# A change to a kernel

A Trainium2 kernel in raw Bass. Each change is traced through the code before it is run; then its result is given, and at the end why.

## The inputs

From the reference program:

~~~python
D_MODEL = 1024
BATCH = 1
SEQ = 256
DEPTH = 2
N_A_LAYERS = DEPTH // 2
N_B_LAYERS = DEPTH - N_A_LAYERS
N_DENSE = (DEPTH + 1) // 2
N_MOE = DEPTH // 2
D_RNN = D_MODEL
RNN_BLOCKS = 8
RNN_BLOCK_W = D_RNN // RNN_BLOCKS
CONV_W = 4
LRU_C = 8.0
HEAD_DIM = 64
N_Q_HEADS = D_MODEL // HEAD_DIM
N_KV_HEADS = 4
GROUP = N_Q_HEADS // N_KV_HEADS
WINDOW = 128
BLOCK = 128
ROPE_THETA = 10000.0
D_FF = 3 * D_MODEL
N_EXPERTS = 8
TOP_K = 2
D_FF_EXPERT = 7 * D_MODEL // 2
EPS = 1e-6
F32 = jnp.float32
kernel_name = "hybrid_rglru_yoco_swa_sink_moe"
~~~

The reference program's inputs, by name, type and shape:

~~~text
x: float32 [1, 256, 1024]
c: float32 [1, 1024]
positions: int32 [1, 256]
ada_w: float32 [2, 1024, 6144]
ada_b: float32 [2, 6144]
mix_norm: float32 [2, 1024]
ffn_norm: float32 [2, 1024]
a_w_in: float32 [1, 1024, 2048]
a_conv_w: float32 [1, 4, 1024]
a_conv_b: float32 [1, 1024]
a_gx_w: float32 [1, 8, 128, 128]
a_gx_b: float32 [1, 1024]
a_ga_w: float32 [1, 8, 128, 128]
a_ga_b: float32 [1, 1024]
a_lambda: float32 [1, 1024]
a_w_out: float32 [1, 1024, 1024]
kv_norm: float32 [1024]
kv_ada_w: float32 [1024, 2048]
kv_ada_b: float32 [2048]
w_kv: float32 [1024, 512]
k_norm: float32 [64]
b_w_q: float32 [1, 1024, 1024]
b_q_norm: float32 [1, 64]
b_sinks: float32 [1, 16]
b_w_o: float32 [1, 1024, 1024]
f_w_gu: float32 [1, 1024, 6144]
f_w_down: float32 [1, 3072, 1024]
m_router: float32 [1, 1024, 8]
m_w_gu: float32 [1, 8, 1024, 7168]
m_w_down: float32 [1, 8, 3584, 1024]
~~~

## The kernel

This version passes the check below. Parts that the changes do not touch are left out, as marked.

~~~python
import math
from contextlib import ExitStack
import concourse.bass as bass
from concourse import mybir
F32 = mybir.dt.float32
I32 = mybir.dt.int32
F32R = mybir.dt.float32r
BF16 = mybir.dt.bfloat16
ALU = mybir.AluOpType
ACT = mybir.ActivationFunctionType
AX = mybir.AxisListType
P = 128
D = 1024
SEQ = 256
KC = D // P
NB = SEQ // P
D_FF = 3 * D
FE = 7 * D // 2
E = 8
# ... lines 20 to 24 left out
CAP = 96
NBLK = -(-SEQ // CAP)
# ... lines 27 to 30 left out
UC = 512
PAIRS_DENSE = D_FF // (2 * P)
TB = 32
TBLKS = CAP // TB
# ... lines 35 to 40 stand in the diff
    def __init__(self, sem):
        self.sem, self.n = sem, 0
    def up(self, ins):
        ins.then_inc(self.sem, 1)
        self.n += 1
def build(nc, x, c, positions, inv_freq, ada_w, ada_b, mix_norm, ffn_norm, a_w_in, a_conv_w, a_conv_b,
          a_gx_w, a_gx_b, a_ga_w, a_ga_b, a_lambda, a_w_out, kv_norm, kv_ada_w, kv_ada_b, w_kv,
          k_norm, b_w_q, b_q_norm, b_sinks, b_w_o, f_w_gu, f_w_down, m_router, m_w_gu, m_w_down, out):
    ctx = ExitStack()
    with ctx:
        def sb(name, shape, dt=F32):
            return ctx.enter_context(nc.sbuf_tensor(name, shape, dt))
        def sem(name):
            return ctx.enter_context(nc.semaphore(name))
# ... lines 55 to 69 left out
        before = sb("before", [P, P], BF16)
        ones_b = sb("ones_b", [P, P], BF16)
        mask = sb("mask", [P, 3 * P])
        iota = sb("iota", [P, NBLK * CAP])
# ... lines 74 to 94 left out
        rt = sb("rt", [P, 12, NB, E + 1])
        rts = sb("rts", [P, 8, NB])
        cnt_i = sb("cnt_i", [P, E + 1], I32)
        lst = sb("lst", [CAP, E])
        lst_i = sb("lst_i", [CAP, E], I32)
        tg = sb("tg", [P, NB, E, 2])
        rank = sb("rank", [P, 3, NB, E])
        tok_i = sb("tok_i", [P, NB, E], I32)
# ... lines 103 to 106 left out
        with ExitStack() as region:
            def shared(name, shape, dt=F32):
                return region.enter_context(nc.sbuf_tensor(name, shape, dt))
            H = shared("H", [P, KC, SEQ])
            G = shared("G", [P, KC, SEQ])
            B = shared("B", [P, KC, SEQ])
# ... lines 113 to 128 left out
        with ExitStack() as region:
            xe = shared("xe", [P, 2, KC, CAP])
            sg = shared("sg", [P, 3 * SW // 4])
            hs = shared("hs", [P, 3 * SW // 4])
            hT = shared("hT", [P, 2, KC, CAP])
            hT_tail = shared("hT_tail", [P, 4, CAP])
            up_tail = shared("up_tail", [CAP, 256])
            y = shared("y", [P, D])
            xg = shared("xg", [P, D])
            pick = shared("pick", [P, NB, E, CAP])
# ... lines 139 to 159 left out
        row_ms, row_rms, row_rstd = mx[:, 0, :], mx[:, 1, :], mx[:, 2, :]
        g2row = xT[:, 0:4, :].rearrange("p k n -> p (k n)")
        orow = xT[:, 4:8, :].rearrange("p k n -> p (k n)")
        sel = mask[:, 0:NB * CAP].rearrange("p (b n) -> p b n", b=NB)
# ... lines 164 to 169 stand in the diff
        CB = P
        CB_FFN, CB_KVN, CB_CONVW, CB_CONVB, CB_GXB, CB_GAB, CB_LAM, CB_C = (
            CB, CB + 16, CB + 24, CB + 56, CB + 64, CB + 72, CB + 80, CB + 88)
        NB_ROWS = 96
# ... lines 174 to 240 left out
        pT_evac = sem("pT_evac")
        pv_mm = sem("pv_mm")
        o_evac = sem("o_evac")
        o_full = sem("o_full")
# ... lines 245 to 250 stand in the diff
        router_w = sem("router_w")
        shift_mm = sem("shift_mm")
        xsq_done = sem("xsq_done")
        ms_ready = sem("ms_ready")
# ... lines 255 to 258 left out
        rank_ready = sem("rank_ready")
# ... lines 260 to 271 left out
        xg_in = sem("xg_in")
        xe_turned = sem("xe_turned")
        xe_scaled = sem("xe_scaled")
        y_moved = sem("y_moved")
        y_ready = sem("y_ready")
        y_plain = sem("y_plain")
        y_added = sem("y_added")
# ... lines 279 to 284 left out
        unit_used = sem("unit_used")
        silu_ready = sem("silu_ready")
        up_moved = sem("up_moved")
        hs_ready = sem("hs_ready")
        hT_ready = sem("hT_ready")
# ... lines 290 to 296 left out
        def moe_part(gu, down, kind, t, h, j):
            side = lambda s: s[:, :].rearrange("p (k n) -> p k n", k=4)[:, 2 * j:2 * j + 2, :]
            if kind == "d":
                r0 = SW * t + 4 * P * h + 2 * P * j
                return [(side, down[r0:r0 + 2 * P, :].rearrange("(i p) n -> p i n", p=P))]
            rows_of = gu.rearrange("(k p) n -> p k n", p=P)[:, 4 * h + 2 * j:4 * h + 2 * j + 2, :]
            if t < SUPERS - 1:
                c0 = SW * t + (FE if kind == "u" else 0)
                return [(side, rows_of[:, :, c0:c0 + SW])]
            return [(lambda s: side(s)[:, :, 0:512], rows_of[:, :, SW * t:FE]),
                    (lambda s: side(s)[:, :, 512:1024], rows_of[:, :, FE + SW * t:2 * FE])]
        def cols_of(w, c0):
            src = w.rearrange("(k p) n -> p k n", p=P)[:, :, c0:c0 + UC]
# ... lines 310 to 425 left out
        def parts_of(kind, t):
            return 2 if (kind, t) == ("g", SUPERS - 1) else 1
        half_at, halves_in = [], [0] * SLOTS
# ... lines 429 to 434 stand in the diff
            job_at.append(per_job[i % RING])
        def slot_free(n, j):
            if n < SLOTS:
                return last_use[U0 + n - RING] if n < 5 else (pv_mm, NH // 2) if n == 5 else last_use[U0 + n - SLOTS]
            return unit_used, 2 * (n - SLOTS) + j + 1
        acc_tasks = 6
        ACC_FREE_AT = {T: T // 2 + 1 for T in range(6)}
        def after(eng, sem, v):
            if not isinstance(v, int) or v > 0:
                eng.wait_ge(sem, v)
# ... lines 445 to 463 left out
        def moe_raw(slot):
            return moe_ring[slot][:, :].rearrange("p (k n) -> p k n", k=4)
        late_bank = lambda v: bank[0 if v == 26 else 7]
# ... lines 467 to 472 stand in the diff
        stat_bank = lambda q: bank[6 if q == 1 else 4]
        ada_bank = lambda v: bank[2 + v % 2]
        row_bank = lambda v: bank[6 + v % 2]
        score_bank = lambda j: bank[2 + j]
        xrow_bank = lambda n, half: bank[((3, 1), (4, 5))[n][half]]
        pos_bank = bank[0][:, 4 * E:7 * E]
# ... lines 479 to 485 stand in the diff
                (pb_rows, 16, kv_norm), (pb_rows, 24, a_conv_w[0].rearrange("l n -> (l n)")),
                (pb_rows, 56, a_conv_b[0]), (pb_rows, 64, a_gx_b[0]), (pb_rows, 72, a_ga_b[0]),
                (pb_rows, 80, a_lambda[0])]
        ROWS_ON_SP = 5
        block = ctx.enter_context(nc.Block())
        @block.sync
        def _(sp):
            sp.dma_start(xin[:, 0:NB, :], x[0].rearrange("(b p) n -> p b n", p=P)).then_inc(x_in, 16)
            for dst, r, src in rows[:ROWS_ON_SP]:
                v = src.rearrange("(r n) -> r n", n=P)
                sp.dma_start(dst[r:r + v.shape[0], :], v).then_inc(par_in, 16)
            for u, parts in enumerate(units):
                s = full_at[u][0]
                if u >= RING:
                    sp.wait_ge(*last_use[u - RING])
                for dst, src in parts:
                    sp.dma_start(dst(ring[s]), src).then_inc(ring_full[s], 16)
                if u == RING - 1:
                    with nc.allow_non_contiguous_dma(reason="256 positions, one per partition"):
                        sp.dma_start(pos_i[:, :], positions[0].rearrange("(b p) -> p b", p=P)).then_inc(misc_in, 16)
                    sp.dma_start(inv_bc[:, :], inv_freq.to_broadcast([P, HD // 2])).then_inc(misc_in, 16)
                    sp.dma_start(kg[:, :], k_norm[None, :].to_broadcast([P, HD])).then_inc(misc_in, 16)
# ... lines 508 to 517 stand in the diff
                gu = m_w_gu[0][bass.ds(e, 1)].rearrange("o r n -> (o r) n")
                down = m_w_down[0][bass.ds(e, 1)].rearrange("o r n -> (o r) n")
                for i, (kind, _, t, h) in enumerate(job_units):
                    for half in range(2):
                        sp.wait_ge(unit_used, j * (2 * UNITS) + (2 * (i - RING) + half + 1))
                        for dst, src in moe_part(gu, down, kind, t, h, half):
                            sp.dma_start(dst(moe_ring[i % RING]), src).then_inc(half_full[i % RING][half], 16)
                for n in range(NB):
                    rows_n = out[0][n * P:(n + 1) * P, :]
                    if n:
                        sp.wait_ge(orow_out, j * 32 + (16 * n - 32 * E))
                    sp.dma_start(orow[:, :], rows_n).then_inc(orow_in, 16)
                    sp.wait_ge(orow_done, j * 4 + (2 * n + 2 - 4 * E))
                    sp.dma_start(rows_n, orow[:, :]).then_inc(orow_out, 16)
            sp.wait_ge(cnt_ready, 1)
            more_jobs(sp, job)
        @block.gpsimd
        def _(pool):
            made = Signal(consts)
            def do(ins):
                made.up(ins)
                pool.wait_ge(consts, made.n)
# ... lines 540 to 548 left out
            do(nc.gpsimd.tensor_copy(before[:, :], sums[:, :]))
            do(nc.gpsimd.tensor_copy(ones_b[:, :], ones[:, :]))
            do(nc.gpsimd.memset(mask[:, :], 0.0))
            for i, (sign, op) in enumerate(((1, ALU.is_ge), (-1, ALU.is_gt), (1, ALU.is_ge))):
                m = mask[:, i * P:(i + 1) * P]
                do(nc.gpsimd.affine_select(out=m, in_=m, compare_op=op, fill=NEG, base=0,
                                           pattern=[[-sign, P]], channel_multiplier=sign))
            do(nc.gpsimd.iota(iota_i[:, :], pattern=[[1, NBLK * CAP]], base=0, channel_multiplier=0))
# ... lines 557 to 583 stand in the diff
            gather(1)
            for e in range(E):
                scatter(e)
                if e + 2 < E:
                    gather(e + 2)
            pool.wait_ge(y_added, 16 * E)
        @block.scalar
        def _(act):
            step = Signal(act_step)
            def then(ins, signal=None):
                s = signal or step
                s.up(ins)
                act.wait_ge(s.sem, s.n)
            for dst, r, src in rows[ROWS_ON_SP:]:
                v = src.rearrange("(r n) -> r n", n=P)
                act.dma_start(dst[r:r + v.shape[0], :], v).then_inc(par_in, 16)
            act.wait_ge(consts, CONSTS)
# ... lines 601 to 645 left out
            def ada_copy(v):
# ... lines 647 to 649 left out
                nc.scalar.activation(sums[:, :], bank[2 + v % 2][:, 0:P], ACT.Copy).then_inc(ada_rowed, 1)
# ... lines 651 to 692 left out
            def dense_hi(n):
                t, part = dense_steps[n]
                if part == 0 or (part == 4 and t % 2 == 0):
                    slot, at = full_at[name_of[("gu", t) if part == 0 else ("down", t // 2)]]
                    act.wait_ge(ring_full[slot], at)
# ... lines 698 to 701 left out
                nc.scalar.activation(dhi[:, n % WB, :], dense_raw(t, part), ACT.Copy).then_inc(dhi_ready, 1)
# ... lines 703 to 705 left out
            for k in range(KC):
                act.wait_ge(fx_ready, k + 1)
                nc.scalar.activation(fh[:, k, :], A[:, k, :], ACT.Copy).then_inc(fh_ready, 1)
            for n, (t, part) in enumerate(dense_steps):
# ... lines 710 to 715 left out
                if (part == 0 and t) or (m == PAIRS_DENSE - 1 and part == 4):
                    act.wait_ge(dense_used, dense_steps.index((m, 3)) + 1)
                    after(act, gl_ready, m)
                    for i in range(2):
                        nc.scalar.activation(silu[:, i, :], bank[i][:, 0:SEQ], ACT.Silu).then_inc(silu_done, 1)
                if (part == 1 and t) or (m == PAIRS_DENSE - 1 and part == 4):
                    act.wait_ge(hid_done, m + 1)
                    nc.scalar.activation(gh[:, m % 2, :, :], silu[:, :, :], ACT.Copy).then_inc(gh_ready, 1)
# ... lines 724 to 747 left out
            def copy_T(T):
                act.wait_ge(qk_tp, T + 1)
                dst = kT if T < 2 else B
# ... lines 751 to 780 left out
            for p in range(NH // 2):
                if p + 1 < NH // 2:
                    exps(p + 1)
                if p == 1:
                    for at, v in enumerate((27, 26)):
                        act.wait_ge(late_mm, at + 1)
                        nc.scalar.activation(late_acc[:, v - 26, :], late_bank(v)[:, :], ACT.Copy).then_inc(late_done, 1)
# ... lines 788 to 795 left out
            for half in range(2):
                act.wait_ge(xrow_tp, half + 1)
# ... lines 798 to 808 left out
            act.dma_start(h_rows.ap().rearrange("(b p) n -> p b n", p=P), htok[:, :, :]).then_inc(h_stored, 16)
            for n in range(NB):
                row = (y, xg)[n]
                for half in (1, 0):
                    nc.scalar.activation(row[:, 512 * half:512 * half + 512], xrow_bank(n, half)[:, :],
                                         ACT.Copy).then_inc(xrow_done, 1)
# ... lines 815 to 817 left out
            then(nc.scalar.activation(rts[:, 4, :], rts[:, 3, :], ACT.Exp), Signal(rt_a))
            def take(first):
                for i in range(2):
                    act.wait_ge(xg_mm, first + i)
                    for k in range(4 * i, 4 * i + 4):
                        ins = nc.scalar.activation(xe[:, 0, k, :], bank[6 + i][:, (k % 4) * CAP:(k % 4 + 1) * CAP],
                                                   ACT.Identity, scale=aff[:, 32 + k:33 + k], bias=mod[:, 88 + k:89 + k])
# ... lines 825 to 836 stand in the diff
                if t < SUPERS - 1:
                    nc.scalar.activation(sg[:, :], gate_banks[:, 0:768], ACT.Silu).then_inc(silu_ready, 1)
                else:
                    nc.scalar.activation(sg[0:CAP, 0:512], gate_banks[0:CAP, 0:512], ACT.Silu).then_inc(silu_ready, 1)
                    for b in range(TBLKS):
                        nc.scalar.activation(up_tail[TB * b:TB * b + TB, :], gate_banks[96:128, 256 * b:256 * b + 256],
                                             ACT.Copy).then_inc(up_moved, 1)
            def last_quarter(b, signal):
                return nc.scalar.activation(y[TB * b:TB * b + TB, 768:1024], y_banks[96:128, 256 * b:256 * b + 256],
                                            ACT.Copy).then_inc(signal, 1)
            def y_out(e):
                act.wait_ge(unit_used, 2 * used_up_to(moe_units, "d", e, SUPERS - 1))
                if e:
# ... lines 850 to 855 stand in the diff
            for n, (kind, e, t, h) in enumerate(moe_units):
                q = SUPERS * e + t
                if h < halves(kind, t) - 1:
                    if kind == "g" and t == 1 and e:
# ... lines 860 to 866 stand in the diff
                    g2_bias()
            y_out(E - 1)
            def job(j, e, blk=0):
                take(j * 2 + (3 - 2 * E))
                for n, (kind, _, t, h) in enumerate(job_units):
                    if h < halves(kind, t) - 1:
                        continue
                    if kind == "g":
                        silu_of(t, j * SUPERS + t, j * UNITS + (n + 1))
                act.wait_ge(unit_used, j * (2 * UNITS) + 2 * UNITS)
                nc.scalar.activation(y[0:CAP, 0:768], y_banks[0:CAP, 0:768], ACT.Copy).then_inc(y_plain, 1)
# ... lines 878 to 880 left out
                nc.scalar.activation(selT, bank[7][0:CAP, 0:SEQ], ACT.Copy).then_inc(selT_ready, 1)
            act.wait_ge(cnt_ready, 1)
            more_jobs(act, job)
        @block.vector
        def _(dve):
            step = Signal(dve_step)
            v_ = nc.vector
            def then(ins, signal=None):
                s = signal or step
                s.up(ins)
                dve.wait_ge(s.sem, s.n)
# ... lines 892 to 908 left out
            def ada_chunk(v, k):
                slot, at = full_at[name_of[("ada", v)]]
                w = ring[slot][:, 0:KC * UC].rearrange("p (k n) -> p k n", k=KC)[:, k, :]
                if k == 0:
                    if v >= 4:
                        dve.wait_ge(ada_mm, v - 3)
                    dve.wait_ge(ring_full[slot], at)
# ... lines 916 to 984 left out
            def conv(k):
                half = side_bank(k // 2)[:, SEQ * (k % 2):SEQ * (k % 2) + SEQ]
# ... lines 987 to 1054 left out
            for i in range(4):
                for k in (2 * i, 2 * i + 1):
                    v_.tensor_scalar(A[:, k, :], A[:, k, :], aff[:, 8 + k:9 + k], mod[:, 24 + k:25 + k],
                                     ALU.mult, ALU.add).then_inc(fx_ready, 1)
# ... lines 1059 to 1063 left out
            for n, (t, part) in enumerate(dense_steps):
# ... lines 1065 to 1069 left out
                if (part == 0 and t) or (m == PAIRS_DENSE - 1 and part == 4):
                    for i in range(2):
                        dve.wait_ge(silu_done, 2 * m + i + 1)
                        ins = v_.tensor_tensor(silu[:, i, :], silu[:, i, :], bank[i][:, SEQ:2 * SEQ], ALU.mult)
                    ins.then_inc(hid_done, 1)
# ... lines 1075 to 1096 left out
            for cos_, sin_, gain in ((cosq, sinq, qg), (cos2, sin2, kg)):
                of = lambda lo: gain[:, None, lo:lo + 32].to_broadcast([P, NB, 32])
# ... lines 1099 to 1107 left out
            def qk(T):
# ... lines 1109 to 1125 left out
                ins = v_.tensor_tensor(q_, ps, cs, ALU.mult)
                ins.then_inc(acc_free[a % 2], 1)
# ... lines 1128 to 1146 left out
            def scores(p):
# ... lines 1148 to 1151 left out
                for j in range(2):
                    h = 2 * p + j
                    for c0, c1, i in ((0, P, 0), (P, 3 * P, 1)):
                        ins = v_.tensor_tensor_reduce(out=Pb[p % 3][:, j, c0:c1], in0=score_bank(j)[:, c0:c1],
# ... lines 1156 to 1161 left out
            def probs(p):
# ... lines 1163 to 1166 left out
                for c0, c1, i in ((0, P, 0), (P, 3 * P, 1)):
                    ins = v_.tensor_tensor(Pb[p % 3][:, :, c0:c1], Pb[p % 3][:, :, c0:c1],
# ... lines 1169 to 1201 left out
            for r in range(2):
                lg, oh = R(3 * r), R(3 * r + 2)
                then(v_.tensor_reduce(col(r), lg, AX.X, ALU.max))
                then(v_.tensor_tensor(R(1), lg, bc(r), ALU.is_equal))
                then(v_.scalar_tensor_tensor(out=R(1), in0=R(1), scalar=-64.0, in1=idx, op0=ALU.mult, op1=ALU.add))
                then(v_.tensor_reduce(col(2), R(1), AX.X, ALU.min))
                then(v_.tensor_tensor(oh, R(1), bc(2), ALU.is_equal))
                if r == 0:
                    then(v_.scalar_tensor_tensor(out=R(3), in0=oh, scalar=-3e38, in1=lg, op0=ALU.mult, op1=ALU.add))
            then(v_.tensor_tensor(mskb[:, :].rearrange("p (b e) -> p b e", b=NB), R(2), R(5), ALU.add),
                 Signal(mask_ready))
            then(v_.tensor_tensor(msk, R(2), R(5), ALU.add))
# ... lines 1214 to 1224 stand in the diff
                then(v_.tensor_tensor(col(6), col(5), col(4), ALU.mult))
                then(v_.tensor_tensor(R(6), R(2), bc(5), ALU.mult))
                then(v_.tensor_tensor(R(7), R(5), bc(6), ALU.mult))
                then(v_.tensor_tensor(gates, R(6), R(7), ALU.add))
            def select(g, e, blk):
                after(dve, xg_mm, g * 2)
                for n in range(NB):
                    ins = v_.tensor_scalar(sel[:, n, :], iota[:, blk * CAP:(blk + 1) * CAP],
                                           rt[:, 10, n, bass.ds(e, 1)], rt[:, 11, n, bass.ds(e, 1)],
                                           ALU.is_equal, ALU.mult)
                ins.then_inc(sel_ready, 1)
            def product(q, u_end):
                dve.wait_ge(unit_used, u_end * 2)
# ... lines 1238 to 1243 stand in the diff
                    quad = hT[32 * g:32 * g + 32, t % 2, :, :]
                    for j in range(TBLKS):
                        v_.transpose(quad[:, 0:6, TB * j:TB * j + TB],
                                     hs[TB * j:TB * j + TB, :].rearrange("p (c g s) -> p c g s", g=4, s=32)[:, :, g, :])
                    ins = v_.transpose(quad[:, 6:8, :].rearrange("p c (j s) -> p j c s", s=TB),
                                       hs[TB * TBLKS:, :].rearrange("p (j c g s) -> p j c g s", j=TBLKS, g=4, s=32)
                                       [:, :, :, g, :])
                ins.then_inc(hT_ready, 1)
            def turn_tail(q):
                dve.wait_ge(hs_ready, q + 1)
                for g in range(4):
                    for j in range(TBLKS):
                        ins = v_.transpose(hT_tail[32 * g:32 * g + 32, :, TB * j:TB * j + TB],
                                           hs[TB * j:TB * j + TB, 0:512].rearrange("p (c g s) -> p c g s", g=4, s=32)
                                           [:, :, g, :])
                ins.then_inc(hT_ready, 1)
# ... lines 1260 to 1266 stand in the diff
                ins.then_inc(xe_turned, 1)
            def product_tail(q, moved):
                dve.wait_ge(silu_ready, q + 1)
                dve.wait_ge(hT_ready, q)
                v_.tensor_tensor(hs[0:CAP, 0:256], sg[0:CAP, 0:256], gate_banks[0:CAP, 512:768], ALU.mult)
                dve.wait_ge(up_moved, moved)
                v_.tensor_tensor(hs[0:CAP, 256:512], sg[0:CAP, 256:512], up_tail[:, :], ALU.mult).then_inc(hs_ready, 1)
            def lists_out():
                dve.wait_ge(lists_mm, 1)
                got = bank[7][:, 0:2 * E].rearrange("p (e w) -> p e w", w=2)
                then(v_.tensor_copy(lst_i[:, :], got[0:CAP, :, 0]))
                then(v_.tensor_copy(lst[:, :], got[0:CAP, :, 1]), Signal(lists_ready))
            def g2_out():
                dve.wait_ge(g2_mm, 1)
                dve.wait_ge(g2_bias_in, 16)
                for i in range(2):
                    half = g2row[:, 512 * i:512 * i + 512]
                    v_.scalar_tensor_tensor(out=half, in0=bank[6 + i][:, :], scalar=1.0, in1=half,
# ... lines 1285 to 1297 stand in the diff
                    dve.wait_ge(y_added, 16 * e)
# ... lines 1299 to 1321 stand in the diff
                    g2_out()
                elif kind == "d" and t == SUPERS - 1:
                    y_scale(e)
            def job(j, e, blk=0):
                select(j + (1 - E), e, blk)
                for b in range(NB):
                    ins = v_.tensor_scalar(selg[:, b, :], iota[:, blk * CAP:(blk + 1) * CAP],
                                           rt[:, 10, b, bass.ds(e, 1)], rt[:, 9, b, bass.ds(e, 1)],
                                           ALU.is_equal, ALU.mult)
                ins.then_inc(selg_ready, 1)
                for n, (kind, _, t, h) in enumerate(job_units):
                    if kind == "u" and h == 1:
# ... lines 1334 to 1340 stand in the diff
                    for i in range(2):
                        dve.wait_ge(back_mm, j * 4 + (2 * n + i + 1 - 4 * E))
                        half = slice(512 * i, 512 * i + 512)
                        then_x(v_.tensor_tensor(back, bank[(2, 3, 6, 7)[2 * n + i]][:, :], g2row[:, half], ALU.mult),
                               j * 4 + (2 * n + i + 1 - 4 * E))
                        v_.tensor_tensor(orow[:, half], orow[:, half], back, ALU.add).then_inc(orow_done, 1)
                        dve.wait_ge(orow_done, j * 4 + (2 * n + i + 1 - 4 * E))
                dve.wait_ge(orow_out, j * 32 + (32 - 32 * E))
            def then_x(ins, at):
                ins.then_inc(orow_mul, 1)
                dve.wait_ge(orow_mul, at)
            more_jobs(dve, job)
        @block.tensor
        def _(pe):
            mm = nc.tensor.matmul
# ... lines 1356 to 1361 left out
            pe.wait_ge(consts, CONSTS)
# ... lines 1363 to 1373 left out
            def arrived(name):
                s, at = full_at[name_of[name]]
                pe.wait_ge(ring_full[s], at)
# ... lines 1377 to 1461 left out
            def gates(k):
# ... lines 1463 to 1516 left out
            for n, (t, part) in enumerate(dense_steps):
# ... lines 1518 to 1522 left out
                if part < 4:
                    for a in range(2):
# ... lines 1525 to 1527 left out
                        for c in range(4):
                            half, i = c // 2, c % 2
# ... lines 1530 to 1558 left out
            def to_T(T):
# ... lines 1560 to 1562 left out
                for i in range(4):
                    src = (kdup[:, T, :, :, :].rearrange("p h t d -> p (h t d)") if T < 2 else qw[:, T % 2, :])
# ... lines 1565 to 1697 left out
            mm(pos_bank[:, 2 * E:3 * E], ones_b[:, :], mskb[:, E:2 * E], start=False, stop=True).then_inc(pos_mm, 1)
# ... lines 1699 to 1714 left out
            def lists():
                pe.wait_ge(pick_ready, NB * E)
                for e in range(E):
                    for n in range(NB):
                        last = mm(bank[7][0:CAP, 2 * e:2 * e + 2], pick[:, n, e, :], tg[:, n, e, :],
                                  start=n == 0, stop=n == NB - 1)
                last.then_inc(lists_mm, 1)
            def rounds(banks, block, w, first, last):
                for c0, n in ((0, 512), (512, 256)):
                    for j in range(TBLKS):
                        mm(banks[TB * j:TB * j + TB, c0:c0 + n], block(j, j), w[:, c0:c0 + n], start=first, stop=last,
                           skip_group_check=True)
                    for r in range(c0 // 256, (c0 + n) // 256):
# ... lines 1728 to 1738 stand in the diff
                        return hT_tail[:, c, TB * n:TB * n + TB]
                    return hT[:, t % 2, c, TB * n:TB * n + TB]
                return rounds(y_banks, block, w[:, i, :], t == 0 and c == 0, t == SUPERS - 1 and c == 3)
            gather(0)
            for n, (kind, e, t, h) in enumerate(moe_units):
                q = SUPERS * e + t
# ... lines 1745 to 1749 left out
                elif kind == "u" and h == 0:
                    after(pe, hs_ready, q)
                elif kind == "d" and h == 0:
                    pe.wait_ge(hT_ready, q + 1)
                    if q and t == 0:
                        pe.wait_ge(y_ready, 2 * e)
                for i in range(4):
                    if i % 2 == 0:
                        pe.wait_ge(half_full[n % SLOTS][i // 2], half_at[n])
# ... lines 1759 to 1772 stand in the diff
                        continue
                    if kind == "d" and (e, t, h) == (0, 0, 0):
                        lists()
                    elif kind == "d" and (e, t, h) == (0, 1, 0):
                        g2_rows()
            def job(j, e, blk=0):
                gather(j + (1 - E))
                for n, (kind, _, t, h) in enumerate(job_units):
                    w = moe_raw(n % RING)
                    if kind == "g" and h == 0:
                        if t == 0:
                            pe.wait_ge(xe_ready, 2 * j + (4 - 2 * E))
                            pe.wait_ge(hs_ready, j * SUPERS + t)
                        pe.wait_ge(silu_ready, j * SUPERS + t)
                    elif kind == "u" and h == 0:
                        pe.wait_ge(hs_ready, j * SUPERS + t)
                    elif kind == "d" and h == 0:
                        pe.wait_ge(hT_ready, j * SUPERS + (t + 1))
                    slot = n % RING
                    for i in range(4):
# ... lines 1793 to 1799 left out
                        if i % 2:
                            last.then_inc(unit_used, 1)
                pe.wait_ge(hT_ready, j * SUPERS + SUPERS)
# ... lines 1803 to 1808 left out
                for n in range(NB):
                    for i in range(2):
                        mm(bank[(2, 3, 6, 7)[2 * n + i]][:, :], selT[:, n * P:(n + 1) * P],
                           y[0:CAP, 512 * i:512 * i + 512], start=True, stop=True).then_inc(back_mm, 1)
            pe.wait_ge(y_ready, 2 * E)
# ... lines 1814 to 1832 left out
~~~

## The check

Each version is built for the chip and then run in the instruction-level simulator with its race detector on. The run must end, and the outputs must be finite and agree with the reference within bounds. A version can fail by a data race, a semaphore race, a deadlock, NaN or inf, wrong values, a read of memory that it has not written, or a refusal by the build. The simulator fills memory that was never written with NaN and refuses most reads of bytes that still belong to an earlier tile.

## Change 1, to the kernel above

~~~diff
--- before.py
+++ after.py
@@ -35,6 +35,12 @@
 SW = 1024
 SUPERS = -(-FE // SW)
 UNITS = 2 * SUPERS + 4 * (SUPERS - 1) + 1
+FIRST = 0
+SORTED = E - 1
+SLOT_RANK = (0, 3, 4, 1, 5, 6, 2)
+FEW = 3
+CAP_FEW = 64
+BLOCKS = [TBLKS] + [2 if r < FEW else TBLKS for r in SLOT_RANK]
 NEG = -1e30
 TWO_PI = (6.28125, 0.0019350051879882812, 3.019916050561733e-07)
 class Signal:
@@ -164,6 +170,10 @@
         selg = rms[:, 0:NB * CAP].rearrange("p (b n) -> p b n", b=NB)
         selT = rstd[0:CAP, :]
         back = silu[:, :, :].rearrange("p b n -> p (b n)")
+        square = lambda i: rt[:, 0:7, :, :].rearrange("p a b e -> p (a b e)")[
+            :, i * SORTED * SORTED:(i + 1) * SORTED * SORTED].rearrange("p (s e) -> p s e", s=SORTED)
+        less, chosen = square(0), square(1)
+        slot_rank, place, order_i = tg[:, 0, 1:E, 1], rank[:, 1, 0, 1:E], tok_i[:, 0, 1:E]
         h_rows = nc.dram_tensor("h_rows", (SEQ, D), F32)
         gates, pos, msk = rt[:, 9, :, 0:E], rt[:, 10, :, 0:E], rt[:, 11, :, 0:E]
         CA_BIAS, CA_MIX = 0, 112
@@ -245,6 +255,8 @@
         rt_mm = sem("rt_mm")
         mask_ready = sem("mask_ready")
         pos_mm = sem("pos_mm")
+        counts_read = sem("counts_read")
+        order_ready = sem("order_ready")
         cnt_ready = sem("cnt_ready")
         rt_a = sem("rt_a")
         rt_d = sem("rt_d")
@@ -429,6 +441,9 @@
         for n, (kind, e, t, h) in enumerate(moe_units):
             halves_in[n % SLOTS] += 16 * parts_of(kind, t)
             half_at.append(halves_in[n % SLOTS])
+        three = [b == TBLKS for b in BLOCKS]
+        up_moves = [TBLKS * sum(three[:e]) for e in range(E + 1)]
+        y_moves = [sum(TBLKS if m else 1 for m in three[:e]) for e in range(E + 1)]
         job_at, per_job = [], [0] * RING
         for i, (kind, _, t, h) in enumerate(job_units):
             per_job[i % RING] += 16 * parts_of(kind, t)
@@ -467,6 +482,7 @@
         gate_banks = psum[:, 0:2, :].rearrange("p b n -> p (b n)")
         up_banks = psum[:, 2:4, :].rearrange("p b n -> p (b n)")
         y_banks = psum[:, 4:6, :].rearrange("p b n -> p (b n)")
+        listed = rank[:, 2, :, :]
         side_bank = lambda T: bank[(0, 1, 6, 7)[T]]
         gate_bank = lambda k: bank[(4, 5)[k % 2]]
         out_half = lambda a: bank[(4, 5, 0, 1)[a // 2]][:, SEQ * (a % 2):SEQ * (a % 2) + SEQ]
@@ -479,7 +495,7 @@
         o_half = lambda a: bank[(0, 1, 7, 2)[a // 2]][:, SEQ * (a % 2):SEQ * (a % 2) + SEQ]
         heads_bank = bank[6]
         turned_bank = bank[7]
-        CONSTS = 17
+        CONSTS = 17 + SORTED
         rows = [(pb_rows, 88, c[0]),
                 (pa_rows, 0, ada_b[0]), (pa_rows, 48, kv_ada_b), (pa_rows, 64, ada_b[1]),
                 (pa_rows, 112, mix_norm.rearrange("l n -> (l n)")), (pb_rows, 0, ffn_norm.rearrange("l n -> (l n)")),
@@ -508,10 +524,19 @@
                     sp.dma_start(qg[:, :], b_q_norm.to_broadcast([P, HD])).then_inc(misc_in, 16)
                     sp.dma_start(sinks[:, :], b_sinks.to_broadcast([P, NH])).then_inc(misc_in, 16)
                     sp.dma_start(rt_w[:, :, :], m_router[0].rearrange("(k p) e -> p k e", p=P)).then_inc(misc_in, 16)
+            taken = {FIRST: (m_w_gu[0][FIRST], m_w_down[0][FIRST])}
+            def weights_of(e):
+                if e not in taken:
+                    if e == 1:
+                        sp.wait_ge(order_ready, 1)
+                    at = sp.value_load(order_i[0:1, e - 1:e], min_val=0, max_val=E - 1)
+                    taken[e] = (m_w_gu[0][bass.ds(at, 1)].rearrange("o r n -> (o r) n"),
+                                m_w_down[0][bass.ds(at, 1)].rearrange("o r n -> (o r) n"))
+                return taken[e]
             for n, (kind, e, t, h) in enumerate(moe_units):
                 for half in range(2):
                     sp.wait_ge(*slot_free(n, half))
-                    for dst, src in moe_part(m_w_gu[0][e], m_w_down[0][e], kind, t, h, half):
+                    for dst, src in moe_part(*weights_of(e), kind, t, h, half):
                         sp.dma_start(dst(moe_ring[n % SLOTS]), src).then_inc(half_full[n % SLOTS][half], 16)
             sp.wait_ge(y_added, 16 * E)
             def job(j, e, blk=0):
@@ -557,27 +582,31 @@
             do(nc.gpsimd.tensor_copy(iota[:, :], iota_i[:, :]))
             do(nc.gpsimd.iota(tok_i[:, :, :], pattern=[[P, NB], [0, E]], base=0, channel_multiplier=1))
             do(nc.gpsimd.tensor_copy(tg[:, :, :, 0], tok_i[:, :, :]))
+            for s in range(SORTED):
+                do(nc.gpsimd.memset(slot_rank[:, s:s + 1], float(SLOT_RANK[s])))
             assert made.n == CONSTS
             pool.wait_ge(rank_ready, 1)
             for e in range(E):
                 for n in range(NB):
-                    nc.gpsimd.tensor_scalar(pick[:, n, e, :], iota[:, 0:CAP], rank[:, 0, n, e:e + 1], None,
+                    nc.gpsimd.tensor_scalar(pick[:, n, e, :], iota[:, 0:CAP], listed[:, n, e:e + 1], None,
                                             ALU.is_equal).then_inc(pick_ready, 1)
             def gather(e):
                 if e == 1:
                     pool.wait_ge(out_set, 16 * NB)
                 else:
                     pool.wait_ge(xe_turned, e - 1)
+                rows_of = TB * BLOCKS[e]
                 nc.gpsimd.indirect_dma_start(
-                    out=xg[0:CAP, :], out_offset=None, in_=h_rows.ap(),
-                    in_offset=bass.IndirectOffsetOnAxis(ap=lst_i[:, e:e + 1], axis=0)).then_inc(xg_in, 16)
+                    out=xg[0:rows_of, :], out_offset=None, in_=h_rows.ap(),
+                    in_offset=bass.IndirectOffsetOnAxis(ap=lst_i[0:rows_of, e:e + 1], axis=0)).then_inc(xg_in, 16)
             def scatter(e):
                 pool.wait_ge(y_ready, 2 * e + 2)
                 if e:
                     pool.wait_ge(y_added, 16 * e)
+                rows_of = TB * BLOCKS[e]
                 nc.gpsimd.indirect_dma_start(
-                    out=out[0], out_offset=bass.IndirectOffsetOnAxis(ap=lst_i[:, e:e + 1], axis=0),
-                    in_=y[0:CAP, :], in_offset=None, compute_op=ALU.add).then_inc(y_added, 16)
+                    out=out[0], out_offset=bass.IndirectOffsetOnAxis(ap=lst_i[0:rows_of, e:e + 1], axis=0),
+                    in_=y[0:rows_of, :], in_offset=None, compute_op=ALU.add).then_inc(y_added, 16)
             pool.wait_ge(lists_ready, 1)
             pool.wait_ge(h_stored, 16)
             pool.wait_ge(g2_done, 2)
@@ -825,12 +854,21 @@
                     ins.then_inc(xe_ready, 1)
             def scale_rows(e):
                 act.wait_ge(xe_turned, e)
+                n = TB * BLOCKS[e]
                 for k in range(KC):
-                    ins = nc.scalar.activation(xe[:, e % 2, k, :], xe[:, e % 2, k, :], ACT.Identity,
+                    ins = nc.scalar.activation(xe[:, e % 2, k, 0:n], xe[:, e % 2, k, 0:n], ACT.Identity,
                                                scale=aff[:, 32 + k:33 + k], bias=mod[:, 88 + k:89 + k])
                 ins.then_inc(xe_scaled, 1)
             def g2_bias():
                 act.dma_start(g2row[:, :], ada_b[1][None, 5 * D:6 * D].to_broadcast([P, D])).then_inc(g2_bias_in, 16)
+            def silu_few(t, q, g_end):
+                act.wait_ge(unit_used, g_end * 2)
+                after(act, hs_ready, q)
+                if t < SUPERS - 1:
+                    nc.scalar.activation(sg[:, 0:512], gate_banks[:, 0:512], ACT.Silu).then_inc(silu_ready, 1)
+                else:
+                    nc.scalar.activation(sg[CAP_FEW:P, 0:512], gate_banks[0:CAP_FEW, 0:512],
+                                         ACT.Silu).then_inc(silu_ready, 1)
             def silu_of(t, q, g_end):
                 act.wait_ge(unit_used, g_end * 2)
                 after(act, hs_ready, q)
@@ -850,6 +888,9 @@
                     act.wait_ge(y_added, 16 * e)
                 else:
                     act.wait_ge(out_set, 16 * NB)
+                if not three[e]:
+                    nc.scalar.activation(y[0:CAP_FEW, 512:1024], y_banks[CAP_FEW:P, 0:512], ACT.Copy).then_inc(y_moved, 1)
+                    return
                 for b in range(TBLKS):
                     last_quarter(b, y_moved)
             take(1)
@@ -860,7 +901,7 @@
                         y_out(e - 1)
                     continue
                 if kind == "g":
-                    silu_of(t, q, n + 1)
+                    (silu_of if three[e] else silu_few)(t, q, n + 1)
                     if t == SUPERS - 1 and e + 1 < E:
                         scale_rows(e + 1)
                 elif kind == "u" and e == 0 and t == 1:
@@ -1214,11 +1255,9 @@
             then(v_.tensor_tensor(col(3), col(1), col(0), ALU.subtract), Signal(rt_d))
             dve.wait_ge(pos_mm, 1)
             then(v_.tensor_copy(pos, pos_bank[:, 0:NB * E].rearrange("p (b e) -> p b e", b=NB)))
+            counts, key = rank[:, 2, 0, :], rank[:, 2, 1, :]
             def counts_and_gates():
-                then(v_.tensor_reduce(rts[:, 7, 0:1], pos_bank[:, NB * E:NB * E + E], AX.X, ALU.max))
-                then(v_.tensor_copy(cnt_i[:, E:E + 1], rts[:, 7, 0:1]))
-                then(v_.tensor_copy(rank[:, 2, 0, :], pos_bank[:, NB * E:NB * E + E]))
-                then(v_.tensor_copy(cnt_i[:, 0:E], pos_bank[:, NB * E:NB * E + E]), Signal(cnt_ready))
+                then(v_.tensor_copy(counts, pos_bank[:, NB * E:NB * E + E]), Signal(counts_read))
                 dve.wait_ge(rt_a, 1)
                 then(v_.tensor_scalar(col(5), col(4), 1.0, None, ALU.add))
                 then(v_.reciprocal(col(5), col(5)))
@@ -1238,6 +1277,35 @@
                 dve.wait_ge(silu_ready, q + 1)
                 after(dve, hT_ready, q)
                 v_.tensor_tensor(hs[:, :], sg[:, :], up_banks[:, 0:768], ALU.mult).then_inc(hs_ready, 1)
+            def product_few(q, u_end):
+                dve.wait_ge(unit_used, u_end * 2)
+                dve.wait_ge(silu_ready, q + 1)
+                after(dve, hT_ready, q)
+                v_.tensor_tensor(hs[:, 0:512], sg[:, 0:512], up_banks[:, 0:512], ALU.mult).then_inc(hs_ready, 1)
+            def turn_few(t, q):
+                dve.wait_ge(hs_ready, q + 1)
+                for g in range(4):
+                    for half in range(2):
+                        for j in range(2):
+                            r0 = CAP_FEW * half + TB * j
+                            ins = v_.transpose(
+                                hT[32 * g:32 * g + 32, t % 2, 4 * half:4 * half + 4, TB * j:TB * j + TB],
+                                hs[r0:r0 + TB, 0:512].rearrange("p (c g s) -> p c g s", g=4, s=32)[:, :, g, :])
+                ins.then_inc(hT_ready, 1)
+            def product_tail_few(q):
+                dve.wait_ge(silu_ready, q + 1)
+                dve.wait_ge(hT_ready, q)
+                v_.tensor_tensor(hs[CAP_FEW:P, 0:512], sg[CAP_FEW:P, 0:512], gate_banks[CAP_FEW:P, 0:512],
+                                 ALU.mult).then_inc(hs_ready, 1)
+            def turn_tail_few(q):
+                dve.wait_ge(hs_ready, q + 1)
+                for g in range(4):
+                    for j in range(2):
+                        r0 = CAP_FEW + TB * j
+                        ins = v_.transpose(hT_tail[32 * g:32 * g + 32, :, TB * j:TB * j + TB],
+                                           hs[r0:r0 + TB, 0:512].rearrange("p (c g s) -> p c g s", g=4, s=32)
+                                           [:, :, g, :])
+                ins.then_inc(hT_ready, 1)
             def turn_hidden(t, q):
                 dve.wait_ge(hs_ready, q + 1)
                 for g in range(4):
@@ -1260,7 +1328,7 @@
             def turn_rows(e):
                 dve.wait_ge(xg_in, 16 * e)
                 for g in range(4):
-                    for j in range(TBLKS):
+                    for j in range(BLOCKS[e]):
                         ins = v_.transpose(xe[32 * g:32 * g + 32, e % 2, :, TB * j:TB * j + TB],
                                            xg[TB * j:TB * j + TB, :].rearrange("p (k g s) -> p k g s", g=4, s=32)
                                            [:, :, g, :])
@@ -1285,13 +1353,38 @@
                                             op0=ALU.add, op1=ALU.add).then_inc(g2_done, 1)
             def ranks():
                 of = lambda i: rank[:, i, :, :]
-                many = rank[:, 2, 0, None, :].to_broadcast([P, NB, E])
+                many = counts[:, None, :].to_broadcast([P, NB, E])
                 then(v_.scalar_tensor_tensor(out=of(0), in0=pos, scalar=-2.0, in1=many, op0=ALU.mult, op1=ALU.add))
                 then(v_.tensor_tensor(of(0), of(0), tg[:, :, :, 0], ALU.add))
                 then(v_.tensor_scalar(of(1), msk, -1.0, 1.0, ALU.mult, ALU.add))
                 then(v_.tensor_tensor(of(0), of(0), of(1), ALU.mult))
-                then(v_.tensor_copy(tg[:, :, :, 1], gates))
-                then(v_.tensor_tensor(of(0), of(0), pos, ALU.add), Signal(rank_ready))
+                then(v_.tensor_tensor(of(0), of(0), pos, ALU.add))
+            def orders():
+                every = lambda ap: ap[:, None, :].to_broadcast([P, SORTED, SORTED])
+                each = lambda ap: ap[:, :, None].to_broadcast([P, SORTED, SORTED])
+                ids = iota[:, 1:E]
+                then(v_.scalar_tensor_tensor(out=key, in0=counts, scalar=float(E), in1=iota[:, 0:E],
+                                             op0=ALU.mult, op1=ALU.add))
+                then(v_.tensor_tensor(less, every(key[:, 1:E]), each(key[:, 1:E]), ALU.is_lt))
+                then(v_.tensor_reduce(place, less, AX.X, ALU.add))
+                then(v_.tensor_scalar(key[:, 1:E], place, float(FEW), float(CAP - CAP_FEW), ALU.is_lt, ALU.mult))
+                then(v_.memset(key[:, 0:1], 0.0))
+                then(v_.tensor_tensor(counts, counts, key, ALU.add))
+                then(v_.tensor_tensor(pos, pos, key[:, None, :].to_broadcast([P, NB, E]), ALU.add))
+                then(v_.tensor_reduce(rts[:, 7, 0:1], counts, AX.X, ALU.max))
+                then(v_.tensor_copy(cnt_i[:, E:E + 1], rts[:, 7, 0:1]))
+                then(v_.tensor_copy(cnt_i[:, 0:E], counts), Signal(cnt_ready))
+                then(v_.tensor_tensor(chosen, each(slot_rank), every(place), ALU.is_equal))
+                then(v_.tensor_tensor(less, chosen, every(ids), ALU.mult))
+                then(v_.tensor_reduce(place, less, AX.X, ALU.add))
+                then(v_.tensor_copy(order_i, place), Signal(order_ready))
+                for n in range(NB):
+                    then(v_.tensor_tensor(less, chosen, every(gates[:, n, 1:E]), ALU.mult))
+                    then(v_.tensor_reduce(tg[:, n, 1:E, 1], less, AX.X, ALU.add))
+                    then(v_.tensor_tensor(less, chosen, every(rank[:, 0, n, 1:E]), ALU.mult))
+                    then(v_.tensor_reduce(listed[:, n, 1:E], less, AX.X, ALU.add))
+                then(v_.tensor_copy(tg[:, :, 0, 1], gates[:, :, 0]))
+                then(v_.tensor_copy(listed[:, :, 0], rank[:, 0, :, 0]), Signal(rank_ready))
             def y_scale(e):
                 dve.wait_ge(unit_used, 2 * used_up_to(moe_units, "d", e, SUPERS - 1))
                 if e:
@@ -1299,23 +1392,32 @@
                 else:
                     dve.wait_ge(out_set, 16 * NB)
                     dve.wait_ge(g2_done, 2)
-                v_.scalar_tensor_tensor(out=y[0:CAP, 0:768], in0=y_banks[0:CAP, 0:768], scalar=lst[:, e:e + 1],
-                                        in1=g2row[0:CAP, 0:768], op0=ALU.mult, op1=ALU.mult).then_inc(y_ready, 1)
-                dve.wait_ge(y_moved, TBLKS * (e + 1))
-                v_.scalar_tensor_tensor(out=y[0:CAP, 768:1024], in0=y[0:CAP, 768:1024], scalar=lst[:, e:e + 1],
-                                        in1=g2row[0:CAP, 768:1024], op0=ALU.mult, op1=ALU.mult).then_inc(y_ready, 1)
+                n, c = (CAP, 768) if three[e] else (CAP_FEW, 512)
+                v_.scalar_tensor_tensor(out=y[0:n, 0:c], in0=y_banks[0:n, 0:c], scalar=lst[0:n, e:e + 1],
+                                        in1=g2row[0:n, 0:c], op0=ALU.mult, op1=ALU.mult).then_inc(y_ready, 1)
+                dve.wait_ge(y_moved, y_moves[e + 1])
+                v_.scalar_tensor_tensor(out=y[0:n, c:1024], in0=y[0:n, c:1024], scalar=lst[0:n, e:e + 1],
+                                        in1=g2row[0:n, c:1024], op0=ALU.mult, op1=ALU.mult).then_inc(y_ready, 1)
             select(0, 0, 0)
             counts_and_gates()
             ranks()
+            orders()
             for n, (kind, e, t, h) in enumerate(moe_units):
-                if kind == "u" and h == 1:
+                if kind == "u" and h == 1 and three[e]:
                     product(SUPERS * e + t, n + 1)
                     turn_hidden(t, SUPERS * e + t)
+                elif kind == "u" and h == 1:
+                    product_few(SUPERS * e + t, n + 1)
+                    turn_few(t, SUPERS * e + t)
                 elif kind == "g" and (t, h) == (SUPERS - 1, 1):
                     if e + 1 < E:
                         turn_rows(e + 1)
-                    product_tail(SUPERS * e + t, TBLKS * (e + 1))
-                    turn_tail(SUPERS * e + t)
+                    if three[e]:
+                        product_tail(SUPERS * e + t, up_moves[e + 1])
+                        turn_tail(SUPERS * e + t)
+                    else:
+                        product_tail_few(SUPERS * e + t)
+                        turn_tail_few(SUPERS * e + t)
                 elif kind == "d" and (e, t, h) == (0, 0, 0):
                     lists_out()
                 elif kind == "d" and (e, t, h) == (0, 1, 0):
@@ -1334,7 +1436,7 @@
                         product(j * SUPERS + t, j * UNITS + (n + 1))
                         turn_hidden(t, j * SUPERS + t)
                     elif kind == "g" and (t, h) == (SUPERS - 1, 1):
-                        product_tail(j * SUPERS + t, j * TBLKS + TBLKS)
+                        product_tail(j * SUPERS + t, j * TBLKS + (up_moves[E] + TBLKS - E * TBLKS))
                         turn_tail(j * SUPERS + t)
                 for n in range(NB):
                     dve.wait_ge(orow_in, j * 32 + (16 * (n + 1) - 32 * E))
@@ -1728,11 +1830,18 @@
                         ins = mm(banks[TB * TBLKS:, 256 * r:256 * r + 256], block(TBLKS, r), w[:, 768:1024],
                                  start=first and r % 2 == 0, stop=last, skip_group_check=True)
                 return ins
-            def in_step(kind, b, h, i, w):
+            def rounds_few(banks, block, w, first, last):
+                for half in range(2):
+                    for j in range(2):
+                        r0 = CAP_FEW * half + TB * j
+                        ins = mm(banks[r0:r0 + TB, 0:512], block(j, j), w[:, 512 * half:512 * half + 512], start=first,
+                                 stop=last, skip_group_check=True)
+                return ins
+            def in_step(kind, b, h, i, w, rounds=rounds):
                 k = 4 * h + i
                 return rounds(gate_banks if kind == "g" else up_banks,
                               lambda j, n: xe[:, b, k, TB * n:TB * n + TB], w[:, i, :], k == 0, k == KC - 1)
-            def down_step(t, h, i, w):
+            def down_step(t, h, i, w, rounds=rounds):
                 c = 4 * h + i
                 def block(j, n):
                     if t == SUPERS - 1:
@@ -1759,14 +1868,14 @@
                     if kind == "g" and t == 0 and i == 0:
                         if e == 0:
                             pe.wait_ge(xe_ready, 1 + h)
-                            pe.wait_ge(cnt_ready, 1)
+                            pe.wait_ge(counts_read, 1)
                             pe.wait_ge(xrow_done, 2 * NB)
                         elif h == 0:
                             pe.wait_ge(xe_scaled, e)
                     if kind == "d":
-                        last = down_step(t, h, i, w)
+                        last = down_step(t, h, i, w, rounds if three[e] else rounds_few)
                     else:
-                        last = in_step(kind, e % 2, h, i, w)
+                        last = in_step(kind, e % 2, h, i, w, rounds if three[e] else rounds_few)
                     if i % 2:
                         last.then_inc(unit_used, 1)
                     if i < 3:
~~~

### Trace

1. Hunks in order.
- Constants: `FIRST`, `SORTED` = 7, `SLOT_RANK`, `FEW` = 3, `CAP_FEW` = 64, `BLOCKS` = [3,2,3,3,2,3,3,2].
- Views: `less`, `chosen` in `rt` rows 0..6; `slot_rank` = `tg[:,0,1:E,1]`, `place` = `rank[:,1,0,1:E]`, `order_i` = `tok_i[:,0,1:E]`.
- Semaphores `counts_read`, `order_ready`.
- Count tables `three`, `up_moves`, `y_moves`.
- `listed` = `rank[:,2,:,:]`.
- `CONSTS` = 24.
- SP: expert weights chosen by `value_load` of `order_i`.
- Pool: memsets of `slot_rank`; `pick` from `listed`; gather and scatter of `rows_of` rows.
- ACT: `scale_rows` width, `silu_few`, a short `y_out`, dispatch.
- DVE: `counts`, `key` in `rank[:,2]`; `*_few` functions; `turn_rows`; `ranks` shortened; `orders`; `y_scale`; dispatch; job wait on `up_moved`.
- PE: `rounds_few`; wait `counts_read` in place of `cnt_ready`.

2. Shapes. `rt` rows 0..6 hold 7×2×9 = 126 elements; `less` takes 0..48, `chosen` 49..97, that is rows 0..5. `gates`, `pos`, `msk` are rows 9..11 and lie outside. R(2), R(5) are last read in `counts_and_gates`, each op closed by `then`. ACT reads `rts`, not `rt`. Pool makes 17 + 7 = 24 increments, matching the assert.

3. Is `slot_rank` or `order_i` ordered against Pool? Pool memsets `tg[:,0,1:8,1]` with `do`, and reads `tok_i` with `do`. PE has `pe.wait_ge(consts, CONSTS)`, now 24, and DVE waits `pos_mm` from PE before `orders`. So the memsets precede `chosen`, and the Pool read of `tok_i` precedes the write of `order_i`. `slot_rank` is read into `chosen` before the n = 0 reduce overwrites `tg[:,0,1:E,1]`. Whether other left-out lines read `tok_i` is not printed.

4. Aliases in `rank`. `counts` = `rank[:,2,0]`, `key` = `rank[:,2,1]`; both are last read at `tensor_copy(cnt_i[:,0:E], counts)` and the `pos` update, before `listed` is written. `place` overwrites `of(1)` after `ranks` is done. `listed[:,:,0]` is filled by the last copy, which raises `rank_ready`; Pool waits on it. `tg[:,:,0,1]` is filled one op before. All 16 `listed` entries are written.

5. The `pos` shift against `select(0,0,0)`. `select` reads `rt[:,10,n,0]` for both n; only the last has `then_inc(sel_ready, 1)` and DVE does not wait on it. Next comes `then(tensor_copy(counts...))` and many more waited ops. The Trainium skill page "PSUM — Partial Sum Buffer" states that the VectorE queue is strict FIFO, and the write to `pos` comes after more than ten waited ops. `key[:,0]` is 0, so expert 0 keeps its positions. The write of `pos` is a write after a read with completed ops between; it closes there.

6. Overflow arithmetic. Experts with `place` < 3 get +32 on `counts` and `pos`. `ranks` used the unshifted values, so `pick` on `iota[0:96]` lists tokens at 0..63 for the few slots, and only rows 0:64 of `lst_i` are gathered. A token with position 64 becomes 96 and falls to block 1 of a job, as a 96-capacity overflow does. Jobs index `gates`, `pos`, weights by true expert id, and those stay in expert order. The three smallest of seven counts sum with 512 picks overall; a third-smallest count near 60 makes few overflow jobs. `more_jobs` is left out. Filler indices in `lst_i[0:64]` are a prefix of a 96-row list that was unique, so they stay unique.

7. SP and deadlock. `weights_of(1)` is evaluated after `sp.wait_ge(*slot_free(n, half))`, then waits `order_ready`. DVE raises it in `orders`, which needs `pos_mm`, `rt_a`, and `select`'s wait `xg_mm` at 0 (skipped). None depends on expert 1's weights. SP makes seven `value_load` calls; a job already uses a dynamic `e` with `bass.ds`. `order_i` holds 1..7, inside the bounds.

8. `counts_read` in place of `cnt_ready`. PE's first gate matmul overwrites bank 0, which holds `pos_bank`. DVE reads it in the `pos` copy and the `counts` copy; the latter raises `counts_read`. No later read of `pos_bank` remains, since `cnt_i` is now taken from `counts`.

9. `rounds_few`, t < 3. Outputs are partitions 0, 32, 64, 96 × columns 0:512, one bank, one quadrant each, one group per quadrant, `start=first`. The Trainium skill page "PSUM — Partial Sum Buffer" states that groups in different quadrants of a bank are independent. Rows 0..63 hold weight columns 0:512, rows 64..127 columns 512:1024. `silu_few` and `product_few` cover all 128 partitions × 512, all written. `turn_few` maps half h, chunk c to `hT` chunk 4h + c, tokens 32j. `down_step` reads `hT[..., c, 0:64]`, written for c = 0..7.

10. Tail, t = 3. The slot holds gate in 0:512 and up in 512:1024, so bank 0 partitions 0..63 are gate and 64..127 up. `silu_few` reads partitions 0:64 and writes `sg[64:128]`; `product_tail_few` has `sg`, PSUM and `hs` all at 64. A 64-partition ACT move from 0 to 64 starts on quadrant bounds; the Trainium skill does not say whether the builder accepts it. ACT's read ends at `silu_ready` before DVE reads bank 0. Who next writes bank 0? The next g unit; its waits sit in lines 1745 to 1749, left out, and `product_tail` already read `gate_banks` under them. `turn_tail_few` fills `hT_tail` tokens 0:64, chunks 0..3.

11. `y` path. Few slot: bank 4 rows 0..63 hold output columns 0:512, rows 64..127 columns 512:1024. After `unit_used`, DVE reads `y_banks[0:64,0:512]` while ACT reads `y_banks[64:128,0:512]`, unordered, both in bank 4. Is that a collision? Quadrants 0,1 against 2,3. The same PSUM page reports that pairs on different quadrants of one bank ran clean. The three-block path has the same form: DVE on partitions 0:96, ACT on 96:128 of banks 4 and 5. The SBUF writes are `y[0:64,0:512]` and `y[0:64,512:1024]`, disjoint.

12. Counts. `y_moves` = [0,3,4,7,10,11,14,17,18]: e = 0 waits 3, e = 1 waits 4, e = 7 waits 18, matching ACT's 3,1,3,3,1,3,3,1. `up_moves` = [0,3,3,6,9,9,12,15,15]: e = 2 waits 6, e = 6 waits 15. First job, j = 8: 24 + (15 + 3 − 24) = 18, which is 15 plus 3. `silu_ready`, `hs_ready`, `hT_ready`, `y_ready`, `unit_used` keep their counts per unit.

13. `sg` reuse. After a few tail, DVE reads `sg[64:128]` and raises `hs_ready`; the next silu has `after(act, hs_ready, q)`. `xe` columns 64:96 go unread in few slots. The gather into `xg[0:96]` after a 64-row one waits `xe_turned`.

14. Weighing. No certain fault is found. The riskiest new accesses are the concurrent bank 4 reads, closed by the quadrant split at `y_banks[CAP_FEW:P, 0:512]`, and the SP load of `order_i`, closed by `sp.wait_ge(order_ready, 1)`. A possible refusal of the 64-partition shift or register pressure remains. The forecast is a pass.

Verdict before the run: it passes the check (chance of passing: 72 in 100).

### Result

The version passed the check. It also gave the right result on a Trainium2 chip.

## Why change 1 passed

A near version read memory that it had not written, or went out of bounds:

~~~text
RuntimeError: Attempt to read data for sbuf tensor xe (id: 79) accessed memory that's potentially conflicting with
  - H (line 115, 
~~~

From that version to this one:

~~~diff
--- before.py
+++ after.py
@@ -855,6 +855,7 @@
             def scale_rows(e):
                 act.wait_ge(xe_turned, e)
+                n = TB * BLOCKS[e]
                 for k in range(KC):
-                    ins = nc.scalar.activation(xe[:, e % 2, k, :], xe[:, e % 2, k, :], ACT.Identity,
+                    ins = nc.scalar.activation(xe[:, e % 2, k, 0:n], xe[:, e % 2, k, 0:n], ACT.Identity,
                                                scale=aff[:, 32 + k:33 + k], bias=mod[:, 88 + k:89 + k])
                 ins.then_inc(xe_scaled, 1)
~~~

The change gives slots 1, 4 and 7 two blocks (`BLOCKS` = [3,2,3,3,2,3,3,2]), and `turn_rows` now loops `for j in range(BLOCKS[e])`. For e = 1 it writes only columns 0:64 of `xe[:, 1, k, :]`. Slot 1 is the first user of buffer 1, since `take(1)` fills only `xe[:, 0]`. Columns 64:96 of buffer 1 therefore have no writer under the name `xe` until `turn_rows(3)`. `xe` is allocated in a region opened after the one holding `H`, so those bytes still belong to an earlier tensor.

The deciding rule is the check's: most reads of bytes that still belong to an earlier tile are refused. The near version's `scale_rows` read `xe[:, e % 2, k, :]`, all 96 columns, and the message names `xe` as "potentially conflicting with" `H`. The instruction is not named; it is likely `scale_rows(1)`. Before the change the full-width read was safe because `turn_rows` wrote all `TBLKS` blocks.

`n = TB * BLOCKS[e]` with `xe[:, e % 2, k, 0:n]` cuts the read to the 64 written columns. `rounds_few` also reads only `block(0, 0)` and `block(1, 1)`, columns 0:64. Because PE never uses columns 64:96 in such a slot, the near version would likely be harmless on a chip; not run.

The trace in hindsight. Step 13 held the deciding fact, "`xe` columns 64:96 go unread in few slots". It quoted neither `0:n` nor the `turn_rows` loop and missed that buffer 1 is first used by a two-block slot. Step 14 ranked bank 4 and `order_i` as riskiest instead. The counts of step 12 recompute as written.

Left-out lines carried step 3 (other readers of `tok_i`), steps 6 and 12 (`more_jobs`, first j = 8) and step 10 (gate waits); "near 60" in step 6 was a guess. The result settles that the build accepts the 64-partition ACT shift and seven `value_load` calls. Whether an overflow job ran is not shown.

To carry over. When a change shortens the loop that fills a buffer for some slots, list every reader of that buffer, in-place scaling included, and compare its width with the written width at the first use of each half of the double buffer. This matters also where the buffer sits on bytes of an earlier region's tensor.
